# A change to a kernel

A Trainium2 kernel in Tile for eight cores. Each change is traced through the code before it is run; then its result is given, and at the end why.

## The inputs

From the reference program:

~~~python
D_MODEL = 1024
BATCH = 1
SEQ = 1024
DEPTH = 1
EPS = 1e-6
A_HEAD_DIM = 64
A_HEADS_PER_GROUP = 4
A_GROUPS = ((128, 1), (512, 4), (2048, 16))
A_HEADS = A_HEADS_PER_GROUP * len(A_GROUPS)
A_WIDTH = A_HEADS * A_HEAD_DIM
A_OUT = A_HEADS_PER_GROUP * A_HEAD_DIM
A_ROT_DIM = A_HEAD_DIM // 4
A_ROPE_THETA = 500000.0
B_HEADS = 8
B_NOPE = 64
B_ROPE = 32
B_QK = B_NOPE + B_ROPE
B_V = 64
B_Q_RANK = 512
B_KV_RANK = 256
B_ROPE_THETA = 10000.0
B_BLOCK = 128
B_OUT = B_HEADS * B_V
D_FF = 4 * D_MODEL
IN_A = 3 * A_WIDTH
IN_B = B_Q_RANK + B_KV_RANK + B_ROPE
IN_G = 2 * D_MODEL
IN_TOTAL = IN_A + IN_B + IN_G
kernel_name = "hybrid_dilated_swa_mla_block"
_drawn_inputs = setup_float32
def setup_float32(seed: int = 0) -> dict:
    key = jax.random.key(0)
    ks = jax.random.split(key, 18)
    f = jnp.float32
    def w(k, shape):
        return jax.random.normal(k, shape, f) * (shape[0] ** -0.5)
    def gain(k, n):
        return 1.0 + 0.05 * jax.random.normal(k, (n,), f)
    return {
        "x": jax.random.normal(ks[0], (BATCH, SEQ, D_MODEL), f),
        "norm_mix_pre": gain(ks[1], D_MODEL),
        "w_in": w(ks[2], (D_MODEL, IN_TOTAL)),
        "b_gate": 0.02 * jax.random.normal(ks[3], (IN_G,), f),
        "mla_q_norm": gain(ks[4], B_Q_RANK),
        "mla_w_uq": w(ks[5], (B_Q_RANK, B_HEADS * B_QK)),
        "mla_kv_norm": gain(ks[6], B_KV_RANK),
        "mla_w_ukv": w(ks[7], (B_KV_RANK, B_HEADS * (B_NOPE + B_V))),
        "w_o_a": w(ks[8], (A_OUT, D_MODEL)),
        "w_o_b": w(ks[9], (B_OUT, D_MODEL)),
        "w_out": w(ks[10], (D_MODEL, D_MODEL)),
        "norm_mix_post": gain(ks[11], D_MODEL),
        "norm_mlp_pre": gain(ks[12], D_MODEL),
        "w_ff1": w(ks[13], (D_MODEL, D_FF)),
        "w_ff2": w(ks[14], (D_FF, D_MODEL)),
        "norm_mlp_post": gain(ks[15], D_MODEL),
    }
def setup_float32(seed=0):
    import zlib
    import numpy as np
    out = dict(_drawn_inputs(seed))
    spreads = {}
    factors = {'b_gate': 8.0}
    for name, (base, spread) in spreads.items():
        noise = np.random.default_rng([zlib.crc32(name.encode()), seed]).standard_normal(out[name].shape)
        drawn = base * np.exp(spread * noise) if base else spread * noise
        out[name] = __import__('jax').numpy.asarray(drawn.astype(out[name].dtype))
    for name, factor in factors.items():
        out[name] = (out[name] * factor).astype(out[name].dtype)
    return out
def setup_inputs():
    return {k: jnp.asarray(v).astype(jnp.bfloat16) for k, v in setup_float32(0).items()}
~~~

## The kernel

This version passes the check below. Lines that stand in the diff are not repeated here, as marked.

~~~python
import ml_dtypes
import numpy as np
from contextlib import ExitStack
import concourse.bass as bass
import concourse.tile as tile
from concourse import mybir
from concourse.kernels.custom_comms.operand import DstId, remote_transfer
from concourse.libnrt import PhysicalAddress, get_dma_mask_from_physical, logical_to_physical_core_id
from concourse.masks import make_identity
F32 = mybir.dt.float32
BF16 = mybir.dt.bfloat16
ACT = mybir.ActivationFunctionType
ALU = mybir.AluOpType
AX = mybir.AxisListType
P = 128
NC = 8
EPS = 1e-6
ALL = ("core_a", "core_b", "hbm")
NEG = -1.0e30
GROUPS = [list(range(NC))]
WIN = (0, 24, 56, 80)
def input_shard_spec() -> dict[str, tuple]:
    return {
        "mla_w_uq": (None, ALL),
        "mla_w_ukv": (None, ALL),
        "w_ff1": (None, "hbm"),
        "w_ff2": ("hbm", None),
    }
def _tables():
    tok = np.arange(1024, dtype=np.float64)
    fa = 500000.0 ** (-(np.arange(8) * 2.0 / 16))
    fb = 10000.0 ** (-(np.arange(16) * 2.0 / 32))
    aa = (tok[:, None].astype(np.float32) * fa.astype(np.float32)[None]).astype(np.float64)
    ab = (tok[:, None].astype(np.float32) * fb.astype(np.float32)[None]).astype(np.float64)
    cs = np.concatenate(
        [np.cos(aa), np.sin(aa), 0.125 * np.cos(aa), 0.125 * np.sin(aa), np.cos(ab), np.sin(ab)], axis=1
    )
    cs = cs.reshape(128, 8, 64).transpose(1, 0, 2).astype(np.float32)
    order = (np.arange(128)[None, :] * 8 + np.arange(8)[:, None]).reshape(-1)
    sc = 96.0 ** -0.5
    ct = np.cos(ab[order]).T * sc
    st = np.sin(ab[order]).T * sc
    qt = np.concatenate([ct, ct, st, st], axis=0)
    masks = np.zeros((8, 128, 2176), np.float32)
    i = np.arange(128)
    r = np.arange(8)
    for c in range(8):
        t = 8 * i + c
        m0 = np.full((128, 8, 48), NEG)
        for j in range(4):
            ks = 8 * (WIN[j] + np.arange(48))[None, :] + r[:, None]
            tq = t[32 * j : 32 * j + 32]
            m0[32 * j : 32 * j + 32] = np.where(np.abs(tq[:, None, None] - ks[None]) <= 64, 0.0, NEG)
        masks[c, :, 0:384] = m0.reshape(128, 384)
        sub = 2 * i + c // 4
        k1 = 2 * i[:, None] + np.arange(2)[None, :]
        masks[c, :, 384:640] = np.where(np.abs(sub[:, None, None] - k1.T[None]) <= 64, 0.0, NEG).reshape(128, 256)
        same = np.where((i[:, None] % 2) == (i[None, :] % 2), 0.0, NEG)
        masks[c, :, 640:768] = same
        k0 = 8 * i[:, None] + r[None, :]
        masks[c, :, 768:1792] = np.where(np.abs(k0[:, :, None] - t[None, None, :]) <= 64, 0.0, NEG).reshape(128, 1024)
        masks[c, :, 1792:2048] = np.where(np.abs(k1[:, :, None] - sub[None, None, :]) <= 64, 0.0, NEG).reshape(128, 256)
        masks[c, :, 2048:2176] = same
    return cs, qt.astype(ml_dtypes.bfloat16), masks.astype(ml_dtypes.bfloat16)
def kernel(tc: tile.TileContext, ins: dict, outs: list) -> None:
    nc = tc.nc
    cs_np, qt_np, mk_np = _tables()
    cs_d = nc.inline_tensor(cs_np, name="rope_rows")
    qt_d = nc.inline_tensor(qt_np, name="rope_cols")
    mk_d = nc.inline_tensor(mk_np, name="band_masks")
    with ExitStack() as es:
        const = es.enter_context(tc.sbuf_pool(name="const", bufs=1))
        wp = es.enter_context(tc.sbuf_pool(name="wp", bufs=7))
        mm = es.enter_context(tc.psum_pool(name="mm", bufs=4))
        big = es.enter_context(tc.psum_pool(name="big", bufs=2))
        at = const
        def mm_tile(shape, dt=F32):
            return mm.tile(shape, dt, name="mm", tag="mm")
        def big_tile():
            return big.tile([P, 1024], F32, name="big", tag="big")
        def bc(ap, shape):
            return ap.to_broadcast(shape)
# ... lines 83 to 163 stand in the diff
        nc.vector.memset(send_k[64:65, :, :], 1.0)
        send_v = at.tile([P, 8, 65], BF16, name="send_v")
        nc.vector.memset(send_v[:, :, 64:65], 1.0)
        kT = at.tile([97, 1024], BF16, name="kT")
        nc.vector.memset(kT[96:97, :], 1.0)
        k2a = at.tile([65, 4, P], BF16, name="k2a")
        nc.vector.memset(k2a[64:65, :, :], 1.0)
        v2 = at.tile([P, 4, 65], BF16, name="v2")
        nc.vector.memset(v2[:, :, 64:65], 1.0)
        vb = at.tile([P, 8, 65], BF16, name="vb")
        nc.vector.memset(vb[:, :, 64:65], 1.0)
        mhalf = const.tile([P, 1], F32, name="mhalf")
        nc.vector.memset(mhalf[:], -0.5)
        mone = const.tile([P, 1], F32, name="mone")
        nc.vector.memset(mone[:], -1.0)
        junk = const.tile([P, 1024], BF16, name="junk")
        def mean_sq(src, n, name, acc=None, scale=None):
            s = acc if acc is not None else const.tile([P, 1], F32, name=name)[:]
            w = src.shape[-1]
            nc.scalar.activation(junk[:, 0:w], src, ACT.Square, scale=n**-0.5 if scale is None else scale, accum_out=s)
            return s
        def rpow(ms, name, power=-0.5):
            r = const.tile([P, 1], F32, name=name)
            t = const.tile([P, 1], F32, name=name + "_t")
            nc.gpsimd.tensor_scalar(t[:], ms, EPS, None, ALU.add)
            nc.gpsimd.tensor_tensor(r[:], t[:], (mhalf if power == -0.5 else mone)[:], ALU.pow)
            return r
        r = rpow(mean_sq(x_sb[:], 1024.0, "ssq_x"), "rx")
        xs = const.tile([P, 1024], BF16, name="xs")
        nc.vector.tensor_scalar(xs[:], x_sb[:], r[:], None, ALU.mult)
        pT = mm_tile([P, 8, P], BF16)
        for k in range(8):
# ... lines 196 to 206 stand in the diff
            x4 = src.rearrange("p h (two f) -> p h two f", two=2)
            cc = bc(cs[:, c_off : c_off + half].unsqueeze(1).unsqueeze(1), [P, heads, 2, half])
            ss = bc(cs[:, s_off : s_off + half].unsqueeze(1).unsqueeze(1), [P, heads, 2, half])
            n = heads * 2 * half
            t1 = rt1[:, 0:n].rearrange("p (h two f) -> p h two f", two=2, f=half)
            t2 = rt2[:, 0:n].rearrange("p (h two f) -> p h two f", two=2, f=half)
            nc.vector.tensor_tensor(t1, x4, cc, ALU.mult)
            nc.vector.tensor_tensor(t2, x4, ss, ALU.mult)
            nc.vector.tensor_tensor(dst[:, :, 0:half], t1[:, :, 0, :], t2[:, :, 1, :], ALU.subtract)
            nc.vector.tensor_tensor(dst[:, :, half : 2 * half], t1[:, :, 1, :], t2[:, :, 0, :], ALU.add)
        ps = proj(w_kv, 288)
        r = rpow(mean_sq(ps[:, 0:256], 256.0, "ssq_kv"), "rkv")
        kvc = at.tile([P, 288], BF16, name="kvc")
        rope(kvc[:, 256:288].unsqueeze(1), ps[:, 256:288].unsqueeze(1), 1, 16, 32, 48)
        nc.vector.tensor_scalar(kvc[:, 0:256], ps[:, 0:256], r[:], None, ALU.mult)
        pT = mm_tile([P, 8, P], BF16)
        for k in range(2):
            nc.tensor.transpose(pT[:, k, :], kvc[:, 128 * k : 128 * k + 128], ident[:])
        nc.tensor.transpose(pT[64:96, 2, :], kvc[:, 256:288], ident[:])
        nc.vector.tensor_copy(send_l[:, 4:6, :], pT[:, 0:2, :])
        nc.vector.tensor_copy(send_l[64:96, 6, :], pT[64:96, 2, :])
        ps = proj(w_qc, 512)
        r = rpow(mean_sq(ps[:], 512.0, "ssq_q"), "rq")
        qc = at.tile([P, 512], BF16, name="qc")
        nc.vector.tensor_scalar(qc[:], ps[:], r[:], None, ALU.mult)
# ... lines 232 to 319 stand in the diff
        ot = at.tile([64, 8, P], BF16, name="ot")
        nc.vector.tensor_copy(ot[:], pT[:])
        og = at.tile([64, 8, P], BF16, name="og")
# ... lines 323 to 335 stand in the diff
        v1a = at.tile([P, 2, 4, 65], BF16, name="v1a")
        nc.vector.tensor_copy(v1a[:], ev_v[:].rearrange("p (r c) h e -> p r c h e", c=4)[:, :, bass.ds(c4, 1), 4:8, :].squeeze(2))
        mx = at.tile([P, 4], F32, name="mx")
        nm = at.tile([P, 4], BF16, name="nm")
        sj = at.tile([P, 2, 2, 384], BF16, name="sj")
        for h in range(4):
            sp = big_tile()
            for j in range(4):
                nc.tensor.matmul(sp[32 * j : 32 * j + 32, 0:384], lhsT=qa[0:64, h, 32 * j : 32 * j + 32], rhs=ev_k[0:64, :, h, WIN[j] : WIN[j] + 48], start=True, stop=True)
            nc.tensor.matmul(sp[:, 512:768], lhsT=qa[0:64, 4 + h, :], rhs=k1a[0:64, :, h, :], start=True, stop=True)
            nc.tensor.matmul(sp[:, 768:896], lhsT=qa[0:64, 8 + h, :], rhs=k2a[0:64, h, :], start=True, stop=True)
            nc.vector.tensor_tensor_reduce(
                sj[:, h % 2, :, :],
                sp[:].rearrange("p (b f) -> p b f", b=2)[:, :, 0:384],
# ... lines 350 to 365 stand in the diff
                lo, hi = 4 * b, min(4 * b + 4, 11)
                w = (hi - lo) * P
                ps = mm_tile([P, 512])
                for t in range(lo, hi):
# ... lines 370 to 403 stand in the diff
        mixT = at.tile([P, 8, P], BF16, name="mixT")
        for b in range(2):
            ps = mm_tile([P, 4, P])
            for m in range(4):
# ... lines 408 to 415 stand in the diff
        yg = const.tile([P, 1024], F32, name="yg", tag="t8_1")
        h1 = const.tile([P, 1024], BF16, name="h1")
        nc.vector.tensor_scalar(g_mp[:], g_mp[:], 0.5, None, ALU.mult)
        for n in range(2):
            sl = slice(512 * n, 512 * n + 512)
            for k in range(8):
                nc.tensor.matmul(py[:, sl], lhsT=mixT[:, k, :], rhs=w_out[k // 4][:, k % 4, sl], start=(k == 0), stop=(k == 7))
            mean_sq(py[:, sl], 4096.0, "", acc=ssy[:, n : n + 1])
            nc.vector.tensor_tensor(yg[:, sl], py[:, sl], g_mp[:, sl], ALU.mult)
        sy = const.tile([P, 1], F32, name="sy")
        nc.gpsimd.tensor_tensor(sy[:], ssy[:, 0:1], ssy[:, 1:2], ALU.add)
        ry = rpow(sy[:], "ry")
        nc.vector.scalar_tensor_tensor(h1[:], yg[:], ry[:], x_sb[:], ALU.mult, ALU.add)
        rh2 = rpow(mean_sq(h1[:], 1024.0, "ssq_h"), "rh2", power=-1.0)
        rh2s = const.tile([P, 1], F32, name="rh2s")
        nc.gpsimd.tensor_scalar(rh2s[:], rh2[:], 1.0 / 32.0, None, ALU.mult)
        pT = mm_tile([P, 8, P], BF16)
        for k in range(8):
            nc.tensor.transpose(pT[:, k, :], h1[:, k::8], ident[:])
        hT = const.tile([P, 8, P], BF16, name="hT")
        nc.vector.tensor_tensor(hT[:], pT[:], bc(g_fpre[:].unsqueeze(2), [P, 8, P]), ALU.mult)
        def pair_send(cc, sem, dst, src):
            for arm in tc.SwitchCoreId([mybir.EngineType.Pool], n=128):
                to = logical_to_physical_core_id(arm.logical ^ 1, 0, trn_type="TRN2")
                pa = PhysicalAddress.from_phys(to)
                cc.remote_dma_fused(
                    [
                        remote_transfer(
                            dst_ids=[DstId(rid=pa.rid, pnc=pa.pnc)],
                            dma_engine_mask=get_dma_mask_from_physical(arm.pa.phys, to),
                            remote_sem=sem.sem,
                            src=src,
                            dst=dst,
                        )
                    ]
                )
        hP = const.tile([P, 8, P], BF16, name="hP")
        fP = const.tile([P, 1024], BF16, name="fP")
        fS = const.tile([P, 1024], BF16, name="fS")
        ffa = const.tile([P, 2, 16, P], BF16, name="ffa", tag="t8_0")
        ff = [ffa[:, s, :, :] for s in range(2)]
        def ff1(s, j, src):
            ps = mm_tile([P, 4, P])
            for m in range(4):
                for k in range(8):
                    nc.tensor.matmul(ps[:, m, :], lhsT=w_f1[j][:, k, P * m : P * m + P], rhs=src[:, k, :], start=(k == 0), stop=(k == 7))
            rl_ = const.tile([P, 4, P], BF16, name="relu", tag="relu", bufs=2)
# ... lines 463 to 469 stand in the diff
            for j in (0, 1):
                ff1(0, j, hT)
            for j in (0, 1):
                ff1(1, j, hP)
            for j in (2, 3):
                ff1(1, j, hP)
            for j in (2, 3):
                ff1(0, j, hT)
            pp = big_tile()
            for n in range(2):
                sl = slice(512 * n, 512 * n + 512)
                for m in range(16):
                    nc.tensor.matmul(pp[:, sl], lhsT=ff[1][:, m, :], rhs=w_f2[m // 4][:, m % 4, sl], start=(m == 0), stop=(m == 15))
                if n == 0:
                    nc.vector.tensor_copy(fS[:, sl], pp[:, sl])
                else:
                    nc.scalar.activation(fS[:, sl], pp[:, sl], ACT.Copy)
            pair_send(cc, cc.sems[1], fP[:], fS[:])
            cc.wait_inc(cc.sems[1], 16, acquire=[fP[:]], expected_ns=3000)
        pf = big_tile()
        ssf = const.tile([P, 2], F32, name="ssf")
        fg = yg
        for n in range(2):
            sl = slice(512 * n, 512 * n + 512)
            for m in range(16):
                nc.tensor.matmul(pf[:, sl], lhsT=ff[0][:, m, :], rhs=w_f2[m // 4][:, m % 4, sl], start=(m == 0), stop=False)
            nc.tensor.matmul(pf[:, sl], lhsT=ident[:], rhs=fP[:, sl], start=False, stop=True)
            mean_sq(pf[:, sl], 1024.0, "", acc=ssf[:, n : n + 1], scale=rh2s[:])
            nc.vector.tensor_tensor(fg[:, sl], pf[:, sl], g_fp[:, sl], ALU.mult)
        sf = const.tile([P, 1], F32, name="sf")
        nc.gpsimd.tensor_tensor(sf[:], ssf[:, 0:1], ssf[:, 1:2], ALU.add)
        rf = rpow(sf[:], "rf")
        ra = const.tile([P, 1], F32, name="ra")
        nc.gpsimd.tensor_tensor(ra[:], rf[:], rh2[:], ALU.mult)
        mine = const.tile([P, 1024], BF16, name="mine")
# ... lines 505 to 510 stand in the diff
~~~

## The check

Each version is built for the chip and then run in the instruction-level simulator with its race detector on. The run must end, and the outputs must be finite and agree with the reference within bounds. A version can fail by a data race, a semaphore race, a deadlock, NaN or inf, wrong values, a read of memory that it has not written, or a refusal by the build. The simulator fills memory that was never written with NaN and refuses most reads of bytes that still belong to an earlier tile. Tile gives a tile its slot at its first write; tiles of one tag take their slots in the order in which the code first writes them, while other ready work may be reordered; a deadlock over slots is found when the kernel is built.

## Change 1, to the kernel above

~~~diff
--- before.py
+++ after.py
@@ -83,81 +83,54 @@
         warm = const.tile([P, 1], F32, name="warm")
         nc.vector.memset(warm[:], 0.0)
         nc.scalar.activation(warm[:], warm[:], ACT.Exp)
+        es.enter_context(tc.manual_schedule(engines={mybir.EngineType.PE, mybir.EngineType.SP}))
         pid = nc.sync.partition_id()
         x_sb = const.tile([P, 1024], BF16, name="x_sb")
         nc.sync.dma_start(out=x_sb[:], in_=ins["x"][0].rearrange("(i c) d -> i c d", c=NC)[:, bass.ds(pid, 1), :].squeeze(1))
+        g_pre = const.tile([P, 8], BF16, name="g_pre")
+        nc.scalar.dma_start(out=g_pre[:], in_=ins["norm_mix_pre"][:].rearrange("(p k) -> p k", k=8))
+        SYNC = mybir.DependencyInfo(mybir.DependencyClass.Sync, mybir.DependencyReason.DATA)
         queue = []
-        def wload(out, in_, eng=None):
-            d = (eng or nc.sync).dma_start(out=out, in_=in_)
+        def wload(out, in_, after=None):
+            d = nc.sync.dma_start(out=out, in_=in_)
             if len(queue) >= 3:
-                tc.add_manual_dep(
-                    d.ins,
-                    queue[-3].ins.name,
-                    mybir.DependencyInfo(mybir.DependencyClass.Sync, mybir.DependencyReason.DATA),
-                    reason="keep few weight loads in flight",
-                )
+                tc.add_manual_dep(d.ins, queue[-3].ins.name, SYNC, reason="keep few weight loads in flight")
+            if after is not None:
+                tc.add_manual_dep(d.ins, after.ins.name, SYNC, reason="let the exchange go first")
             queue.append(d)
         win = ins["w_in"][:].rearrange("(p k) n -> p k n", k=8)
-        def load_w(cols, eng=None, split=1):
+        def load_w(cols, src=win, after=None):
             t = wp.tile([P, 8, 512], BF16, name="w", tag="w")
             o = 0
-            kk = 8 // split
             for a, b in cols:
-                for s in range(split):
-                    wload(t[:, kk * s : kk * s + kk, o : o + b - a], win[:, kk * s : kk * s + kk, a:b], eng)
+                kk = 4 if b - a == 512 else 8
+                for k in range(0, 8, kk):
+                    wload(t[:, k : k + kk, o : o + b - a], src[:, k : k + kk, a:b], after)
                 o += b - a
             return t
         def load_rows(src, lo, nk):
             t = wp.tile([P, 4, 1024], BF16, name="w", tag="w")
-            wload(t[:, 0:nk, :], src.rearrange("(k p) n -> p k n", p=P)[:, lo : lo + nk, :])
+            for k in range(0, nk, 2):
+                wload(t[:, k : k + 2, :], src.rearrange("(k p) n -> p k n", p=P)[:, lo + k : lo + k + 2, :])
             return t
         w_kv = load_w([(2816, 3104)])
-        w_qc = load_w([(2304, 2816)], eng=nc.scalar, split=2)
-        g_pre = const.tile([P, 8], BF16, name="g_pre")
-        nc.sync.dma_start(out=g_pre[:], in_=ins["norm_mix_pre"][:].rearrange("(p k) -> p k", k=8))
+        w_qc = load_w([(2304, 2816)])
         cs = const.tile([P, 64], F32, name="cs")
         nc.sync.dma_start(out=cs[:], in_=cs_d[bass.ds(pid, 1), :, :].squeeze(0))
         w_k = load_w([(768, 1280)])
-        w_v = load_w([(1536, 2048)])
         uq = const.tile([P, 4, 128], BF16, name="uq")
-        nc.sync.dma_start(out=uq[:, :, 0:96], in_=ins["mla_w_uq"][:].rearrange("(k p) n -> p k n", p=P))
         ukv = const.tile([P, 2, 128], BF16, name="ukv")
-        nc.sync.dma_start(out=ukv[:], in_=ins["mla_w_ukv"][:].rearrange("(k p) n -> p k n", p=P))
         gq = const.tile([P, 4], BF16, name="gq")
         gkv = const.tile([P, 2], BF16, name="gkv")
+        qtab = const.tile([P, 1024], BF16, name="qtab")
         with nc.allow_non_contiguous_dma(reason="small gains"):
+            nc.sync.dma_start(out=uq[:, :, 0:96], in_=ins["mla_w_uq"][:].rearrange("(k p) n -> p k n", p=P))
+            nc.sync.dma_start(out=ukv[:], in_=ins["mla_w_ukv"][:].rearrange("(k p) n -> p k n", p=P))
             nc.sync.dma_start(out=gq[:], in_=ins["mla_q_norm"][:].rearrange("(k p) -> p k", p=P))
             nc.sync.dma_start(out=gkv[:], in_=ins["mla_kv_norm"][:].rearrange("(k p) -> p k", p=P))
-        qtab = const.tile([P, 1024], BF16, name="qtab")
         nc.sync.dma_start(out=qtab[64:128, :], in_=qt_d[:, :])
-        w_q0 = load_w([(0, 512)])
-        w_2 = load_w([(512, 768), (1280, 1536)])
-        w_v2 = load_w([(2048, 2304)])
-        masks = const.tile([P, 2176], BF16, name="masks")
-        nc.sync.dma_start(out=masks[:], in_=mk_d[bass.ds(pid, 1), :, :].squeeze(0))
-        brow = const.tile([1, 2048], BF16, name="brow")
-        nc.sync.dma_start(out=brow[:], in_=ins["b_gate"][:].unsqueeze(0))
-        w_g = [load_w([(3104 + 512 * j, 3616 + 512 * j)]) for j in range(4)]
-        g_mp = const.tile([P, 1024], BF16, name="g_mp")
-        nc.sync.dma_start(out=g_mp[:], in_=ins["norm_mix_post"][:].partition_broadcast(P))
-        g_fp = const.tile([P, 1024], BF16, name="g_fp")
-        nc.sync.dma_start(out=g_fp[:], in_=ins["norm_mlp_post"][:].partition_broadcast(P))
-        g_fpre = const.tile([P, 8], BF16, name="g_fpre")
-        nc.sync.dma_start(out=g_fpre[:], in_=ins["norm_mlp_pre"][:].rearrange("(p k) -> p k", k=8))
-        w_oa = load_rows(ins["w_o_a"][:], 0, 2)
-        w_ob = load_rows(ins["w_o_b"][:], 0, 4)
-        w_out = [load_rows(ins["w_out"][:], 4 * j, 4) for j in range(2)]
-        wf1 = ins["w_ff1"][:].rearrange("(p k) n -> p k n", k=8)
-        w_f1 = []
-        for j in range(4):
-            t = wp.tile([P, 8, 512], BF16, name="w", tag="w")
-            wload(t[:], wf1[:, :, 512 * j : 512 * j + 512])
-            w_f1.append(t)
-        w_f2 = [load_rows(ins["w_ff2"][:], 4 * j, 4) for j in range(4)]
         ident = const.tile([P, P], BF16, name="ident")
         make_identity(nc, ident[:])
-        ones1 = const.tile([1, P], BF16, name="ones1")
-        nc.vector.memset(ones1[:], 1.0)
         send_l = at.tile([P, 7, P], BF16, name="send_l")
         nc.vector.memset(send_l[:, 6, :], 0.0)
         send_k = at.tile([65, 8, P], BF16, name="send_k")
@@ -196,11 +169,32 @@
             nc.tensor.transpose(pT[:, k, :], xs[:, k::8], ident[:])
         xT = const.tile([P, 8, P], BF16, name="xT")
         nc.vector.tensor_tensor(xT[:], pT[:], bc(g_pre[:].unsqueeze(2), [P, 8, P]), ALU.mult)
-        def proj(w, n):
+        fillers = []
+        def fill(n):
+            while n > 0 and fillers:
+                try:
+                    next(fillers[0])
+                    n -= 1
+                except StopIteration:
+                    fillers.pop(0)
+        def finish(g):
+            while g in fillers:
+                fill(1)
+        def queue_fill(g):
+            fillers.append(g)
+            return g
+        def proj_steps(w, n, done):
             ps = mm_tile([P, 512])
             for k in range(8):
                 nc.tensor.matmul(ps[:, 0:n], lhsT=xT[:, k, :], rhs=w[:, k, 0:n], start=(k == 0), stop=(k == 7))
-            return ps
+                if k == 7:
+                    done(ps)
+                yield
+        def proj(w, n):
+            got = []
+            for _ in proj_steps(w, n, got.append):
+                pass
+            return got[0]
         rt1 = at.tile([P, 128], F32, name="rt1")
         rt2 = at.tile([P, 128], F32, name="rt2")
         def rope(dst, src, heads, half, c_off, s_off):
@@ -232,88 +226,164 @@
         pT = mm_tile([P, 8, P], BF16)
         for k in range(4):
             nc.tensor.transpose(pT[:, k, :], qc[:, 128 * k : 128 * k + 128], ident[:])
-        nc.vector.tensor_copy(send_l[:, 0:4, :], pT[:, 0:4, :])
+        ready = nc.vector.tensor_copy(send_l[:, 0:4, :], pT[:, 0:4, :])
+        w_v = load_w([(1536, 2048)], after=ready)
+        w_q0 = load_w([(0, 512)])
+        w_2 = load_w([(512, 768), (1280, 1536)])
+        masks = const.tile([P, 2176], BF16, name="masks")
+        nc.sync.dma_start(out=masks[:], in_=mk_d[bass.ds(pid, 1), :, :].squeeze(0))
+        w_v2 = load_w([(2048, 2304)])
+        brow = const.tile([16, P], BF16, name="brow")
+        nc.sync.dma_start(out=brow[:], in_=ins["b_gate"][:].rearrange("(n p) -> n p", p=P))
+        w_g = [load_w([(3104 + 512 * j, 3616 + 512 * j)]) for j in range(4)]
+        w_oa = load_rows(ins["w_o_a"][:], 0, 2)
+        w_ob = load_rows(ins["w_o_b"][:], 0, 4)
+        g_mp = const.tile([P, 1024], BF16, name="g_mp")
+        nc.sync.dma_start(out=g_mp[:], in_=ins["norm_mix_post"][:].partition_broadcast(P))
+        g_fp = const.tile([P, 1024], BF16, name="g_fp")
+        nc.sync.dma_start(out=g_fp[:], in_=ins["norm_mlp_post"][:].partition_broadcast(P))
+        g_fpre = const.tile([P, 8], BF16, name="g_fpre")
+        nc.sync.dma_start(out=g_fpre[:], in_=ins["norm_mlp_pre"][:].rearrange("(p k) -> p k", k=8))
+        w_out = [load_rows(ins["w_out"][:], 4 * j, 4) for j in range(2)]
+        wf1 = ins["w_ff1"][:].rearrange("(p k) n -> p k n", k=8)
+        w_f1 = [load_w([(512 * j, 512 * j + 512)], src=wf1) for j in range(4)]
+        w_f2 = [load_rows(ins["w_ff2"][:], 4 * j, 4) for j in range(4)]
         def qk_rows(ps, lo, n, scale, name, coff):
             h = n // 64
             t = at.tile([P, n], BF16, name=name)
             nc.scalar.activation(t[:], ps[:, lo : lo + n], ACT.Copy, scale=scale)
             rope(t[:].rearrange("p (h e) -> p h e", e=64)[:, :, 0:16], ps[:, lo : lo + n].rearrange("p (h e) -> p h e", e=64)[:, :, 0:16], h, 8, coff, coff + 8)
             return t
-        def heads_T(dst, srcs):
+        def heads_T(dst, s):
             pT = mm_tile([P, 8, P], BF16)
-            n = 0
-            for s in srcs:
-                for k in range(s.shape[-1] // P):
-                    nc.tensor.transpose(pT[:, n, :], s[:, P * k : P * k + P], ident[:])
-                    n += 1
+            n = s.shape[-1] // P
+            for k in range(n):
+                nc.tensor.transpose(pT[:, k, :], s[:, P * k : P * k + P], ident[:])
             nc.vector.tensor_copy(dst[0:64, 0 : 2 * n : 2, :], pT[0:64, 0:n, :])
             nc.vector.tensor_copy(dst[0:64, 1 : 2 * n : 2, :], pT[64:128, 0:n, :])
+        def gather(dst, src, sem):
+            inc = cc.remote_dma_broadcast_einops(dst[:].rearrange("p r s t -> p r (s t)"), src[:].rearrange("p s t -> p (s t)"), remote_sem=sem, repeat="R p f -> S p R f")
+            cc.wait_inc(sem, inc, acquire=[dst[:]])
+        qa = at.tile([65, 12, P], BF16, name="qa")
+        rows = {}
+        def fill_v(ps):
+            nc.scalar.activation(send_v[:, :, 0:64], ps[:].rearrange("p (h e) -> p h e", e=64), ACT.Copy)
+            gather(ev_v, send_v, cc.sems[2])
+        def fill_q0(ps):
+            rows["q0"] = qk_rows(ps, 0, 512, 0.125, "q01", 16)
+        def fill_2(ps):
+            rows["q2"] = qk_rows(ps, 0, 256, 0.125, "q2", 16)
+            rows["k2"] = qk_rows(ps, 256, 256, 1.0, "k2", 0)
+        def fill_v2(ps):
+            nc.scalar.activation(v2[:, :, 0:64], ps[:, 0:256].rearrange("p (h e) -> p h e", e=64), ACT.Copy)
+        gates = at.tile([P, 16, P], BF16, name="gates")
+        bg = const.tile([P, 16], F32, name="bg")
+        def gate_steps(j):
+            if j == 0:
+                pb = mm_tile([P, 16], BF16)
+                nc.tensor.transpose(pb[:], brow[:], ident[0:16, 0:16])
+                nc.vector.tensor_scalar(bg[:], pb[:], 0.5, None, ALU.mult)
+            ps = mm_tile([P, 4, P])
+            for m in range(4):
+                for k in range(8):
+                    nc.tensor.matmul(ps[:, m, :], lhsT=w_g[j][:, k, P * m : P * m + P], rhs=xT[:, k, :], start=(k == 0), stop=(k == 7))
+                    if k == 3:
+                        yield
+                n = 4 * j + m
+                nc.scalar.activation(gates[:, n, :], ps[:, m, :], ACT.Tanh, scale=0.5, bias=bg[:, n : n + 1])
+                yield
         ev_l = at.tile([P, 8, 7, P], BF16, name="ev_l")
         ev_k = at.tile([65, 8, 8, P], BF16, name="ev_k", tag="t16")
         ev_v = at.tile([P, 8, 8, 65], BF16, name="ev_v")
         with tc.collective(replica_groups=GROUPS, shared_outs=[ev_l[:], ev_k[:], ev_v[:]], sems=3) as cc:
-            inc = cc.remote_dma_broadcast_einops(ev_l[:].rearrange("p r s t -> p r (s t)"), send_l[:].rearrange("p s t -> p (s t)"), remote_sem=cc.sems[0], repeat="R p f -> S p R f")
-            cc.wait_inc(cc.sems[0], inc, acquire=[ev_l[:]])
-            heads_T(send_k, [qk_rows(proj(w_k, 512), 0, 512, 1.0, "k01", 0)])
-            inc = cc.remote_dma_broadcast_einops(ev_k[:].rearrange("p r s t -> p r (s t)"), send_k[:].rearrange("p s t -> p (s t)"), remote_sem=cc.sems[1], repeat="R p f -> S p R f")
-            cc.wait_inc(cc.sems[1], inc, acquire=[ev_k[:]])
-            ps = proj(w_v, 512)
-            nc.scalar.activation(send_v[:, :, 0:64], ps[:].rearrange("p (h e) -> p h e", e=64), ACT.Copy)
-            inc = cc.remote_dma_broadcast_einops(ev_v[:].rearrange("p r s t -> p r (s t)"), send_v[:].rearrange("p s t -> p (s t)"), remote_sem=cc.sems[2], repeat="R p f -> S p R f")
-            cc.wait_inc(cc.sems[2], inc, acquire=[ev_v[:]])
-        nc.vector.tensor_tensor(uq[:, :, 0:96], uq[:, :, 0:96], bc(gq[:].unsqueeze(2), [P, 4, 96]), ALU.mult)
-        nc.vector.tensor_scalar(uq[:, :, 96:112], uq[:, :, 80:96], -1.0, None, ALU.mult)
-        nc.vector.tensor_copy(uq[:, :, 112:128], uq[:, :, 64:80])
-        nc.vector.tensor_tensor(ukv[:], ukv[:], bc(gkv[:].unsqueeze(2), [P, 2, P]), ALU.mult)
-        qT = at.tile([97, 1024], BF16, name="qT")
-        nc.vector.tensor_copy(kT[64:96, :].rearrange("p (r t) -> p r t", t=P), ev_l[64:96, :, 6, :])
-        rp = at.tile([P, 2, 512], BF16, name="rp")
-        for hf in range(2):
-            sl = slice(512 * hf, 512 * hf + 512)
-            ps = mm_tile([P, 512])
-            for k in range(2):
-                nc.tensor.matmul(ps[0:64, :], lhsT=ukv[:, k, 0:64], rhs=ev_l[:, 4 * hf : 4 * hf + 4, 4 + k, :], start=(k == 0), stop=(k == 1))
-            nc.scalar.activation(kT[0:64, sl], ps[0:64, :], ACT.Copy)
-        for hf in range(2):
-            sl = slice(512 * hf, 512 * hf + 512)
-            ps = mm_tile([P, 512])
-            for k in range(4):
-                nc.tensor.matmul(ps[:], lhsT=uq[:, k, :], rhs=ev_l[:, 4 * hf : 4 * hf + 4, k, :], start=(k == 0), stop=(k == 3))
-            nc.scalar.activation(qT[0:64, sl], ps[0:64, :], ACT.Copy, scale=96.0 ** -0.5)
-            nc.vector.tensor_tensor(rp[64:96, 0, :], ps[64:96, :], qtab[64:96, sl], ALU.mult)
-            nc.vector.tensor_tensor(rp[64:96, 1, :], ps[96:128, :], qtab[96:128, sl], ALU.mult)
-            nc.vector.tensor_tensor(qT[64:96, sl], rp[64:96, 0, :], rp[64:96, 1, :], ALU.add)
+            gather(ev_l, send_l, cc.sems[0])
+            heads_T(send_k, qk_rows(proj(w_k, 512), 0, 512, 1.0, "k01", 0))
+            gather(ev_k, send_k, cc.sems[1])
+            nc.vector.tensor_tensor(uq[:, :, 0:96], uq[:, :, 0:96], bc(gq[:].unsqueeze(2), [P, 4, 96]), ALU.mult)
+            nc.vector.tensor_scalar(uq[:, :, 96:112], uq[:, :, 80:96], -1.0, None, ALU.mult)
+            nc.vector.tensor_copy(uq[:, :, 112:128], uq[:, :, 64:80])
+            nc.vector.tensor_tensor(ukv[:], ukv[:], bc(gkv[:].unsqueeze(2), [P, 2, P]), ALU.mult)
+            qT = at.tile([97, 1024], BF16, name="qT")
+            nc.vector.tensor_copy(kT[64:96, :].rearrange("p (r t) -> p r t", t=P), ev_l[64:96, :, 6, :])
+            rp = at.tile([P, 2, 512], BF16, name="rp")
+            for hf in range(2):
+                sl = slice(512 * hf, 512 * hf + 512)
+                ps = mm_tile([P, 512])
+                for k in range(2):
+                    nc.tensor.matmul(ps[0:64, :], lhsT=ukv[:, k, 0:64], rhs=ev_l[:, 4 * hf : 4 * hf + 4, 4 + k, :], start=(k == 0), stop=(k == 1))
+                nc.scalar.activation(kT[0:64, sl], ps[0:64, :], ACT.Copy)
+            for hf in range(2):
+                sl = slice(512 * hf, 512 * hf + 512)
+                ps = mm_tile([P, 512])
+                for k in range(4):
+                    nc.tensor.matmul(ps[:], lhsT=uq[:, k, :], rhs=ev_l[:, 4 * hf : 4 * hf + 4, k, :], start=(k == 0), stop=(k == 3))
+                nc.scalar.activation(qT[0:64, sl], ps[0:64, :], ACT.Copy, scale=96.0 ** -0.5)
+                nc.vector.tensor_tensor(rp[64:96, 0, :], ps[64:96, :], qtab[64:96, sl], ALU.mult)
+                nc.vector.tensor_tensor(rp[64:96, 1, :], ps[96:128, :], qtab[96:128, sl], ALU.mult)
+                nc.vector.tensor_tensor(qT[64:96, sl], rp[64:96, 0, :], rp[64:96, 1, :], ALU.add)
+            queue_fill(proj_steps(w_v, 512, fill_v))
+            fill(99)
+        queue_fill(proj_steps(w_q0, 512, fill_q0))
+        queue_fill(proj_steps(w_2, 512, fill_2))
+        queue_fill(proj_steps(w_v2, 256, fill_v2))
+        for j in range(4):
+            queue_fill(gate_steps(j))
         zm = at.tile([P, 8], BF16, name="zm")
         pt = [at.tile([P, 8, 512], BF16, name="pt%d" % hf, tag="t8_%d" % hf) for hf in range(2)]
         om = at.tile([P, 8, 64], BF16, name="om")
         rl = at.tile([P, 8], F32, name="rl")
-        for hf in range(2):
-            for t in range(4 * hf, 4 * hf + 4):
-                sp = big_tile()
-                for n in range(2):
-                    nc.tensor.matmul(sp[:, 512 * n : 512 * n + 512], lhsT=qT[0:96, P * t : P * t + P], rhs=kT[0:96, 512 * n : 512 * n + 512], start=True, stop=True)
-                nc.vector.tensor_reduce(zm[:, t : t + 1], sp[:], axis=AX.X, op=ALU.max, negate=True)
+        def mla_s(t):
+            sp = big_tile()
+            for n in range(2):
+                nc.tensor.matmul(sp[:, 512 * n : 512 * n + 512], lhsT=qT[0:96, P * t : P * t + P], rhs=kT[0:96, 512 * n : 512 * n + 512], start=True, stop=True)
+            nc.vector.tensor_reduce(zm[:, t : t + 1], sp[:], axis=AX.X, op=ALU.max, negate=True)
+        def mla_max(hf):
             ps = mm_tile([P, 4, P])
             for t in range(4):
                 nc.tensor.matmul(ps[96:97, t, :], lhsT=zm[:, 4 * hf + t : 4 * hf + t + 1], rhs=ident[:], start=True, stop=True)
             nc.vector.tensor_copy(qT[96:97, 512 * hf : 512 * hf + 512], ps[96:97, :, :].rearrange("p a b -> p (a b)"))
-            if hf == 0:
-                ps = mm_tile([P, 8, 64])
-                for t in range(8):
-                    for k in range(2):
-                        nc.tensor.matmul(ps[:, t, :], lhsT=ev_l[:, t, 4 + k, :], rhs=ukv[:, k, 64:128], start=(k == 0), stop=(k == 1))
-                nc.scalar.activation(vb[:, :, 0:64], ps[:], ACT.Copy)
-        for hf in range(2):
+        def mla_st(hf, kt):
+            ps = mm_tile([P, 512])
+            nc.tensor.matmul(ps[:], lhsT=kT[:, P * kt : P * kt + P], rhs=qT[:, 512 * hf : 512 * hf + 512], start=True, stop=True)
+            nc.scalar.activation(pt[hf][:, kt, :], ps[:], ACT.Exp)
+        def mla_pv(hf, t, po):
             for kt in range(8):
-                ps = mm_tile([P, 512])
-                nc.tensor.matmul(ps[:], lhsT=kT[:, P * kt : P * kt + P], rhs=qT[:, 512 * hf : 512 * hf + 512], start=True, stop=True)
-                nc.scalar.activation(pt[hf][:, kt, :], ps[:], ACT.Exp)
-            po = mm_tile([P, 4, P])
-            for t in range(4):
-                for kt in range(8):
-                    nc.tensor.matmul(po[:, t, 0:65], lhsT=pt[hf][:, kt, P * t : P * t + P], rhs=vb[:, kt, :], start=(kt == 0), stop=(kt == 7))
+                nc.tensor.matmul(po[:, t, 0:65], lhsT=pt[hf][:, kt, P * t : P * t + P], rhs=vb[:, kt, :], start=(kt == 0), stop=(kt == 7))
+        def mla_norm(hf, po):
             nc.vector.reciprocal(rl[:, 4 * hf : 4 * hf + 4], po[:, :, 64:65].squeeze(2))
             nc.vector.tensor_tensor(om[:, 4 * hf : 4 * hf + 4, :], po[:, :, 0:64], bc(rl[:, 4 * hf : 4 * hf + 4].unsqueeze(2), [P, 4, 64]), ALU.mult)
+        for t in range(4):
+            mla_s(t)
+            fill(1)
+        ps = mm_tile([P, 8, 64])
+        for t in range(8):
+            for k in range(2):
+                nc.tensor.matmul(ps[:, t, :], lhsT=ev_l[:, t, 4 + k, :], rhs=ukv[:, k, 64:128], start=(k == 0), stop=(k == 1))
+        nc.scalar.activation(vb[:, :, 0:64], ps[:], ACT.Copy)
+        mla_max(0)
+        fill(2)
+        for i in range(4):
+            mla_s(4 + i)
+            mla_st(0, 2 * i)
+            mla_st(0, 2 * i + 1)
+        fill(2)
+        mla_max(1)
+        po = mm_tile([P, 4, P])
+        for i in range(4):
+            fill(1)
+            mla_st(1, 2 * i)
+            mla_pv(0, i, po)
+            mla_st(1, 2 * i + 1)
+        mla_norm(0, po)
+        fill(4)
+        po = mm_tile([P, 4, P])
+        for i in range(4):
+            mla_pv(1, i, po)
+        mla_norm(1, po)
+        while "k2" not in rows:
+            fill(1)
+        heads_T(qa[:, 0:8, :], rows["q0"])
+        fill(4)
         pT = mm_tile([64, 8, P], BF16)
         for t in range(8):
             nc.tensor.transpose(pT[:, t, :], om[:, t, :], ident[:])
@@ -323,13 +393,8 @@
         with tc.collective(replica_groups=GROUPS, shared_outs=[og[:]], sems=1) as cc:
             inc = cc.remote_dma_broadcast_einops(og[:], ot[:], remote_sem=cc.sems[0], rearrange="R p S f -> S p R f")
             cc.wait_inc(cc.sems[0], inc, acquire=[og[:]])
-        qa = at.tile([65, 12, P], BF16, name="qa")
-        heads_T(qa[:, 0:8, :], [qk_rows(proj(w_q0, 512), 0, 512, 0.125, "q01", 16)])
-        ps2 = proj(w_2, 512)
-        heads_T(qa[:, 8:12, :], [qk_rows(ps2, 0, 256, 0.125, "q2", 16)])
-        heads_T(k2a, [qk_rows(ps2, 256, 256, 1.0, "k2", 0)])
-        ps = proj(w_v2, 256)
-        nc.scalar.activation(v2[:, :, 0:64], ps[:, 0:256].rearrange("p (h e) -> p h e", e=64), ACT.Copy)
+        heads_T(qa[:, 8:12, :], rows["q2"])
+        heads_T(k2a, rows["k2"])
         c4 = nc.vector.partition_id() % 4
         k1a = at.tile([65, 2, 4, P], BF16, name="k1a")
         nc.vector.tensor_copy(k1a[:], ev_k[:].rearrange("p (r c) s t -> p r c s t", c=4)[:, :, bass.ds(c4, 1), 4:8, :].squeeze(2))
@@ -350,16 +415,19 @@
                 masks[:, 0:768].rearrange("p (b f) -> p b f", b=2),
                 1.0, -3.0e38, ALU.add, ALU.max, mx[:, h : h + 1],
             )
+            fill(1)
+        fill(3)
         nc.vector.tensor_scalar(nm[:], mx[:], -1.0, None, ALU.mult)
         ps = mm_tile([P, 4, P])
         for h in range(4):
             nc.tensor.matmul(ps[64:65, h, :], lhsT=nm[:, h : h + 1], rhs=ident[:], start=True, stop=True)
         for g in range(3):
             nc.vector.tensor_copy(qa[64:65, 4 * g : 4 * g + 4, :], ps[64:65, :, :])
-        po = mm_tile([P, 4, P])
-        for h in range(4):
+        fill(4)
+        pod = mm_tile([P, 4, P])
+        pds = []
+        def dil_st(h):
             kk = [ev_k[:, t, h, :] for t in range(8)] + [k1a[:, t, h, :] for t in range(2)] + [k2a[:, h, :]]
-            vv = [ev_v[:, t, h, :] for t in range(8)] + [v1a[:, t, h, :] for t in range(2)] + [v2[:, h, :]]
             qq = [qa[:, h, :]] * 8 + [qa[:, 4 + h, :]] * 2 + [qa[:, 8 + h, :]]
             pd = at.tile([P, 11, P], BF16, name="pd", tag="pd", bufs=2)
             for b in range(3):
@@ -370,34 +438,25 @@
                     nc.tensor.matmul(ps[:, P * (t - lo) : P * (t - lo) + P], lhsT=kk[t], rhs=qq[t], start=(t == lo), stop=False)
                 nc.tensor.matmul(ps[:, 0:w], lhsT=ident[:], rhs=masks[:, 768 + 512 * b : 768 + 512 * b + w], start=False, stop=True)
                 nc.scalar.activation(pd[:, lo:hi, :].rearrange("p a b -> p (a b)"), ps[:, 0:w], ACT.Exp)
+            return pd
+        def dil_pv(h, pd):
+            vv = [ev_v[:, t, h, :] for t in range(8)] + [v1a[:, t, h, :] for t in range(2)] + [v2[:, h, :]]
             for t in range(11):
-                nc.tensor.matmul(po[:, h, 0:65], lhsT=pd[:, t, :], rhs=vv[t], start=(t == 0), stop=(t == 10))
+                nc.tensor.matmul(pod[:, h, 0:65], lhsT=pd[:, t, :], rhs=vv[t], start=(t == 0), stop=(t == 10))
+        prev = dil_st(0)
+        for h in range(1, 4):
+            fill(1)
+            cur = dil_st(h)
+            dil_pv(h - 1, prev)
+            prev = cur
+        fill(3)
+        dil_pv(3, prev)
         rd = at.tile([P, 4], F32, name="rd")
-        nc.vector.reciprocal(rd[:], po[:, :, 64:65].squeeze(2))
+        nc.vector.reciprocal(rd[:], pod[:, :, 64:65].squeeze(2))
         oa = at.tile([P, 4, 64], BF16, name="oa")
-        nc.vector.tensor_tensor(oa[:], po[:, :, 0:64], bc(rd[:].unsqueeze(2), [P, 4, 64]), ALU.mult)
-        pT = mm_tile([P, 8, P], BF16)
-        for k in range(2):
-            nc.tensor.transpose(pT[:, k, :], oa[:, 2 * k : 2 * k + 2, :].rearrange("p a b -> p (a b)"), ident[:])
-        oaT = at.tile([P, 2, P], BF16, name="oaT")
-        nc.vector.tensor_copy(oaT[:], pT[:, 0:2, :])
-        gates = at.tile([P, 16, P], BF16, name="gates")
-        for j in range(4):
-            ps = mm_tile([P, 4, P])
-            for m in range(4):
-                for k in range(8):
-                    nc.tensor.matmul(ps[:, m, :], lhsT=w_g[j][:, k, P * m : P * m + P], rhs=xT[:, k, :], start=(k == 0), stop=False)
-                c = 512 * j + P * m
-                nc.tensor.matmul(ps[:, m, :], lhsT=brow[:, c : c + P], rhs=ones1[:], start=False, stop=True)
-            nc.scalar.activation(gates[:, 4 * j : 4 * j + 4, :], ps[:], ACT.Tanh, scale=0.5)
+        nc.vector.tensor_tensor(oa[:], pod[:, :, 0:64], bc(rd[:].unsqueeze(2), [P, 4, 64]), ALU.mult)
+        fill(99)
         m1 = at.tile([P, 8, P], BF16, name="m1")
-        for b in range(2):
-            ps = mm_tile([P, 4, P])
-            for m in range(4):
-                for k in range(2):
-                    n = P * (4 * b + m)
-                    nc.tensor.matmul(ps[:, m, :], lhsT=w_oa[:, k, n : n + P], rhs=oaT[:, k, :], start=(k == 0), stop=(k == 1))
-            nc.vector.scalar_tensor_tensor(m1[:, 4 * b : 4 * b + 4, :], gates[:, 4 * b : 4 * b + 4, :], 1.0, ps[:], ALU.add, ALU.mult)
         obT = at.tile([P, 4, P], BF16, name="obT")
         nc.vector.tensor_copy(obT[0:64, :, :], og[:, 0::2, :])
         nc.scalar.activation(obT[64:128, :, :], og[:, 1::2, :], ACT.Copy)
@@ -408,8 +467,20 @@
                 for k in range(4):
                     n = P * (4 * b + m)
                     nc.tensor.matmul(ps[:, m, :], lhsT=w_ob[:, k, n : n + P], rhs=obT[:, k, :], start=(k == 0), stop=(k == 3))
+            nc.vector.scalar_tensor_tensor(mixT[:, 4 * b : 4 * b + 4, :], gates[:, 8 + 4 * b : 12 + 4 * b, :], 1.0, ps[:], ALU.add, ALU.mult)
+        pT = mm_tile([P, 8, P], BF16)
+        for k in range(2):
+            nc.tensor.transpose(pT[:, k, :], oa[:, 2 * k : 2 * k + 2, :].rearrange("p a b -> p (a b)"), ident[:])
+        oaT = at.tile([P, 2, P], BF16, name="oaT")
+        nc.vector.tensor_copy(oaT[:], pT[:, 0:2, :])
+        for b in range(2):
+            ps = mm_tile([P, 4, P])
+            for m in range(4):
+                for k in range(2):
+                    n = P * (4 * b + m)
+                    nc.tensor.matmul(ps[:, m, :], lhsT=w_oa[:, k, n : n + P], rhs=oaT[:, k, :], start=(k == 0), stop=(k == 1))
+            nc.vector.scalar_tensor_tensor(m1[:, 4 * b : 4 * b + 4, :], gates[:, 4 * b : 4 * b + 4, :], 1.0, ps[:], ALU.add, ALU.mult)
             half = mixT[:, 4 * b : 4 * b + 4, :]
-            nc.vector.scalar_tensor_tensor(half, gates[:, 8 + 4 * b : 12 + 4 * b, :], 1.0, ps[:], ALU.add, ALU.mult)
             nc.vector.tensor_tensor(half, half, m1[:, 4 * b : 4 * b + 4, :], ALU.add)
         py = big_tile()
         ssy = const.tile([P, 2], F32, name="ssy")
@@ -463,7 +534,7 @@
             nc.scalar.activation(rl_[:], ps[:], ACT.Relu)
             nc.vector.tensor_tensor(ff[s][:, 4 * j : 4 * j + 4, :], rl_[:], rl_[:], ALU.mult)
         every = at.tile([P, 8, 1024], BF16, name="every", tag="t16")
-        cc = es.enter_context(tc.collective(replica_groups=GROUPS, shared_outs=[hP[:], fP[:], every[:]], sems=3))
+        cc = es.enter_context(tc.collective(replica_groups=GROUPS, shared_outs=[hP[:], fP[:], every[:]], sems=4))
         if True:
             pair_send(cc, cc.sems[0], hP[:].rearrange("p k t -> p (k t)"), hT[:].rearrange("p k t -> p (k t)"))
             cc.wait_inc(cc.sems[0], 16, acquire=[hP[:]], expected_ns=3000)
@@ -505,6 +576,28 @@
         for n in range(2):
             sl = slice(512 * n, 512 * n + 512)
             nc.vector.scalar_tensor_tensor(mine[:, sl], fg[:, sl], ra[:], h1[:, sl], ALU.mult, ALU.add)
-        inc = cc.remote_dma_broadcast_einops(every[:], mine[:], remote_sem=cc.sems[2], repeat="R p f -> S p R f")
-        cc.wait_inc(cc.sems[2], inc, acquire=[every[:]])
-        nc.sync.dma_start(out=outs[0][0].rearrange("(i r) d -> i r d", r=8), in_=every[:])
+            for arm in tc.SwitchCoreId([mybir.EngineType.Pool], n=256):
+                rank = arm.logical % NC
+                first = arm.logical - rank
+                phys = [logical_to_physical_core_id(first + q, arm.node_id_4, trn_type="TRN2") for q in range(NC)]
+                masks_to_0 = [get_dma_mask_from_physical(q, phys[0]) for q in phys]
+                if rank:
+                    pa = PhysicalAddress.from_phys(phys[0])
+                    cc.remote_dma_fused(
+                        [
+                            remote_transfer(
+                                dst_ids=[DstId(rid=pa.rid, pnc=pa.pnc)],
+                                dma_engine_mask=masks_to_0[rank],
+                                remote_sem=cc.sems[2 + n].sem,
+                                src=mine[:, sl],
+                                dst=every[:, rank, sl],
+                            )
+                        ]
+                    )
+                else:
+                    inc = sum(bin(q).count("1") for q in masks_to_0[1:])
+                    cc.wait_inc(cc.sems[2 + n], inc, acquire=[every[:]], expected_ns=3000)
+            orow = outs[0][0].rearrange("(i r) d -> i r d", r=8)
+            with tc.If(pid == 0):
+                nc.sync.dma_start(out=orow[:, 1:8, sl], in_=every[:, 1:8, sl])
+                nc.sync.dma_start(out=orow[:, 0:1, sl], in_=mine[:, sl].unsqueeze(1))
~~~

### Trace

1. Hunks in diff order.
   - Setup: `manual_schedule` on PE and SP; `g_pre` goes to the ACT queue; `wload` gains `after`; loads are cut in two; `ones1` goes.
   - Projections become generators with `fill`.
   - Late loads move behind `ready`; `brow` becomes [16,128]; `gate_steps` uses `bg`; the latent projections move inside the first collective.
   - MLA is cut into `mla_s`, `mla_max`, `mla_st`, `mla_pv`, `mla_norm`.
   - q and k of group 2 come from `rows`.
   - The dilated loop is split into `dil_st` and `dil_pv`; the w_ob block precedes the w_oa block.
   - `sems=4`; the tail sends halves of `mine` to rank 0, which alone stores.

2. Does the fixed SP order starve a load? Tag `w` has 7 slots of 8 KiB: `w_kv, w_qc, w_k, w_v, w_q0, w_2, w_v2`. Load 8, `w_g[0]`, needs `w_kv` free, which its projection has done. `w_g[3]` needs `w_v`, drained by `fill(99)` in the collective. `w_oa`, `w_ob`, `w_out[0]` take the slots of `w_q0`, `w_2`, `w_v2`; `w_out[1]` and `w_f1[0..2]` take those of the four gates; `w_f1[3]` and `w_f2[0..2]` take those of `w_oa`, `w_ob` and the two `w_out`. `w_f2[3]` needs `w_f1[0]`, whose last reader `ff1(1, 0, hP)` precedes `pp`. Each release lies on PE before the first use of the waiting load, so there is no cycle.

3. Can `after=ready` close a loop? `ready` copies transposes of `qc`, which need `w_qc` and `x_sb`, both earlier on SP. `uq`, `ukv`, `qtab` also precede it. The dependency points forward only.

4. Are all bytes loaded after the split? For 512 columns, `kk = 4` gives k 0..3 and 4..7. For 288, 256 or the pair of 256s, `kk = 8` gives one piece each. `load_rows` with nk=2 gives rows 0..1; with nk=4 gives 0..1 and 2..3. Complete.

5. PSUM slots with paused fillers. Only `fillers[0]` advances, so at most one filler `ps` is open. Beside it, `po` or `pod` is open, leaving two of `mm`'s four slots for score tiles. Does a rotating slot choice block? The removed dilated loop held `po` across 9 `ps` tiles and built, so slots come from the free ones, in agreement with the statement that a slot is given at first write. The two remaining slots are freed by ACT reads that need no later PE work.

6. Does interleaving damage accumulation? A filler pauses after k=3 of a group, and other matmuls run, but in other tiles and therefore banks. The Trainium skill's PSUM page says a starting matmul clears bits over its own bank and written quadrants only. In `gate_steps`, m+1 starts in the bank that ACT reads for m. Tile serializes the same bank between two engines, and the group of m is already finished. `mla_pv` likewise finishes each `po[:, t]` before the next. No partial sum is lost.

7. Gate bias. `brow[n, p]` is b[128n+p]; the transpose gives `pb[p, n]`, shape [128,16], from lhsT [16,128] and `ident[0:16, 0:16]`; BF16 out matches BF16 in. `bg` is half of it in F32. `ACT.Tanh, scale=0.5, bias=bg[:, n : n + 1]` gives tanh(0.5·ps + 0.5·b), equal to the old expression with the bias row inside `ps`. n = 4j+m matches the column 512j+128m. `bg` is written at j=0, before the first gate activation. Values hold.

8. Filler counts. Projections have 8 yields each, gates 8 each. MLA fills: 4 after `mla_s`, 2, 2, 4 in the loop, 4, total 16. The 16th step is k=7 of `w_2`, so `fill_2` has set `k2` and `q2`; the `while` loop guards this anyway. `fill(4)` plus four `fill(1)` complete `w_v2`, so `v2` is written before `dil_pv`. Then 3+4+3+3=13 gate steps, and `fill(99)` drains the other 19. `gates` is whole before `mixT`.

9. MLA order. `mla_max(0)` writes row 96 of `qT` columns 0..511 before the first `mla_st(0, ...)`; i=0..3 covers kt 0..7. `mla_max(1)` follows `mla_s(7)`, before `mla_st(1, 0)`. `vb` is written before `mla_pv(0, 0)`. `kT` row 96 is the memset one. No read precedes its writer.

10. `pd` has two buffers: `dil_st(2)` follows `dil_pv(0)`, and `dil_st(3)` follows `dil_pv(1)`, so at most two are live. `mixT` gets the ob half for b=0,1 and then adds `m1` for b=0,1; the sum is the old one.

11. First collective across cores. `gather` closes over `cc`, bound when it is called, inside the `with`. The order l, k, v is unchanged. The v projection now follows PE work that waits for `ev_l`, but no core's l send needs v. No cross-core wait cycle appears.

12. The tail. For n=0, ranks 1..7 send `mine[:, 0:512]` to `every[:, rank, 0:512]` on core 0 with `sems[2]`; n=1 uses columns 512..1023 and `sems[3]`. Can the second half satisfy the first wait? No, the semaphores differ, which is why `sems=4`. Rank 0 waits for the sum of bits of seven masks, the same masks the senders use. Whether each engine in a mask adds one to the remote semaphore lies in the library; a DMA's semaphore counts participating engines in the Trainium skill's DMA page for local copies, which fits. The pair's 16 would be a full mask.

13. Do reads race with the second half? Core 0's DMA reads columns 0..511 of `every` rows 1..7 after the acquire; late remote writes go to 512..1023. Row 0 is taken from `mine`, so the unwritten `every[:, 0, :]` is not read. On other ranks the `If` skips the reads. `every` shares tag `t16` with `ev_k`, but the collective that shares it opens where it did before.

14. Output. Token 8i+r maps to `orow[i, r]`; rank r holds those rows. Only the core with `pid == 0` stores. Whether the check compares outputs of other cores is not printed; the old code stored the full result on every core.

15. Space falls: `brow` drops from 4096 to 256 bytes per partition and `ones1` goes, against 64 bytes for `bg`. Operands are legal: the Pool never reads PSUM, and `pb` is read by VectorE.

16. The riskiest new access is rank 0's read of `every`, closed by the wait on `cc.sems[2 + n]` with `acquire=[every[:]]` and the matching masks. What remains open is library behaviour of masks, the 256-arm switch, and the single-core store. No printed line leads to a failure, so the forecast is a pass with some doubt about the tail.

Verdict before the run: it passes the check (chance of passing: 72 in 100).

### Result

The version passed the check.

## Why change 1 passed

A near version read memory that it had not written, or went out of bounds:

~~~text
concourse.bass_interp.WorkerFailure: Worker process crashed during simulation: 5 (exit code 1), 6 (exit code 1)
Worker 5 raised RuntimeError: Attempt to read data for sbuf tensor every_1101 (id: 118) accessed memory that's potentially conflicting with
- ev_k_304 (line 296, id: 73)
(The other workers' errors are in this exception's `raised`, and on stderr.)
~~~

From that version to this one:

~~~diff
--- before.py
+++ after.py
@@ -599,4 +599,5 @@
                     cc.wait_inc(cc.sems[2 + n], inc, acquire=[every[:]], expected_ns=3000)
             orow = outs[0][0].rearrange("(i r) d -> i r d", r=8)
-            nc.sync.dma_start(out=orow[:, 1:8, sl], in_=every[:, 1:8, sl])
-            nc.sync.dma_start(out=orow[:, 0:1, sl], in_=mine[:, sl].unsqueeze(1))
+            with tc.If(pid == 0):
+                nc.sync.dma_start(out=orow[:, 1:8, sl], in_=every[:, 1:8, sl])
+                nc.sync.dma_start(out=orow[:, 0:1, sl], in_=mine[:, sl].unsqueeze(1))
~~~

The place most easily broken is the read of `every` at the tail. `every` shares tag `t16` with `ev_k`, and after this change nothing writes `every` on a core other than rank 0: the senders' only destination is `phys[0]`, and `dst=every[:, rank, sl]` names bytes there. The old tail pushed `mine` into `every` on all cores, so an unconditional store was sound then.

The line that keeps the new tail right is `with tc.If(pid == 0):` around both stores. It limits `in_=every[:, 1:8, sl]` to the core that received the rows and announced the count in `cc.wait_inc(cc.sems[2 + n], inc, acquire=[every[:]], expected_ns=3000)`. Such a wait executes nothing by itself; it makes that core's later reads of `every` wait, and after the arms join, a dependent waits for the largest count.

The near version lacks only that `If`. Workers 5 and 6 crashed, and worker 5's message names `every_1101` against `ev_k_304`: the slot still held the earlier tile's bytes on that core. The rule, that most reads of bytes belonging to an earlier tile are refused, comes from the check and shows in the message. Row 0 is safe because it is taken from `mine`.

On a chip. No chip run of this version is shown, and a pass in the simulator leaves that open.

The trace in hindsight. The forecast was right. Step 13 decided it: "On other ranks the `If` skips the reads", with row 0 taken from `mine`; the near version's message confirms what that `If` prevents. In step 2, seven slots in load order give `w_g[0..3]` those of `w_kv`, `w_qc`, `w_k`, `w_v`, and leave `w_f2[3]` on `w_f1[0]`, as the step says. In step 8, 4+2+2+4+4 is 16, and the 32 gate steps are 13 and 19. In step 15, `brow` does fall from 4096 to 256 bytes per partition. Steps 12 and 14 rested on library and check behaviour not printed; the pass settles both in the simulator.

To carry over. When a broadcast to all cores becomes a send to one core, check that every later read of the receiving tile is confined to that core, especially where the tile shares a tag with an earlier one.
